# A change to a kernel

A Trainium2 kernel in Tile. Each change is traced through the code before it is run; then its result is given, and at the end why.

## The inputs

From the reference program:

~~~python
D_MODEL = 1024
BATCH = 1
SEQ = 256
DEPTH = 2
HGRN_WIDTH = D_MODEL // 2
HGRN_HEAD_DIM = 128
HGRN_HEADS = HGRN_WIDTH // HGRN_HEAD_DIM
HGRN_CHUNK = 64
HGRN_PROJ = 4 * HGRN_WIDTH
RWKV_WIDTH = D_MODEL // 2
RWKV_HEAD_DIM = 64
RWKV_HEADS = RWKV_WIDTH // RWKV_HEAD_DIM
RWKV_DECAY_LORA = 64
RWKV_AAA_LORA = 64
RWKV_GATE_LORA = 128
RWKV_LN_EPS = 64e-5
RWKV_PROJ = 3 * RWKV_WIDTH + RWKV_DECAY_LORA + RWKV_AAA_LORA + RWKV_GATE_LORA
AR_PROJ = HGRN_PROJ + RWKV_PROJ
ATTN_HEADS = 8
ATTN_HEAD_DIM = D_MODEL // ATTN_HEADS
MOBA_BLOCK = 256
MOBA_TOPK = 3
MOBA_QCHUNK = 64
ROPE_THETA = 10000.0
D_FF = 4 * D_MODEL
PLE_DIM = 256
N_EVEN = (DEPTH + 1) // 2
N_ODD = DEPTH // 2
NORM_EPS = 1e-6
DEPTH_2 = 1
CHUNK = 64
D_MIX = D_MODEL
C_CONV = D_MIX // 4
CONV_WIDTH = 31
N_HEADS = 8
HEAD_DIM = 64
D_ATT = N_HEADS * HEAD_DIM
D_Q_LAT = 256
D_KV_LAT = 128
IDX_HEADS = 8
IDX_DIM = 64
TOPK_MAX = 256
Q_BLOCK = 128
C_POOL = D_MIX // 4
POOL_WINDOWS = (2, 4, 8, 16)
N_GROUPS = 4
def setup_inputs(seed=0):
    out = dict(first_inputs(seed))
    for name, value in second_inputs(seed + 1).items():
        if name != "x":
            out[name + "_2"] = value
    return out
def setup_inputs(seed=0):
    import zlib
    import numpy as np
    out = dict(_drawn_inputs(seed))
    spreads = {}
    factors = {'hgrn_lb': 3.672,
     'hgrn_onorm': 2.802,
     'rwkv_w2': 8.0,
     'rwkv_a2': 3.958,
     'rwkv_kk': 8.0,
     'rwkv_ka': 2.883,
     'rwkv_ln_w': 3.048,
     'rwkv_ln_b': 6.899,
     'q_norm': 8.0,
     'k_norm': 8.0,
     'norm1_g_2': 8.0,
     'conv_b_2': 8.0,
     'conv_ln_g_2': 8.0,
     'conv_ln_b_2': 8.0,
     'q_norm_g_2': 8.0,
     'kv_norm_g_2': 8.0,
     'w_uq_2': 3.973,
     'w_uk_2': 3.839,
     'pool_scale_2': 7.923,
     'norm2_g_2': 6.173,
     'router_g_b_2': 8.0,
     'router_e_b_2': 8.0}
    for name, (base, spread) in spreads.items():
        noise = np.random.default_rng([zlib.crc32(name.encode()), seed]).standard_normal(out[name].shape)
        drawn = base * np.exp(spread * noise) if base else spread * noise
        out[name] = jnp.asarray(drawn.astype(out[name].dtype))
    for name, factor in factors.items():
        out[name] = (out[name] * factor).astype(out[name].dtype)
    return out
~~~

## The kernel

This version passes the check below. Parts that the changes do not touch are left out, as marked.

~~~python
from contextlib import ExitStack
import numpy as np
import concourse.bass as bass
import concourse.tile as tile
from concourse import mybir
from concourse._compat import with_exitstack
F32 = mybir.dt.float32
F32R = mybir.dt.float32r
U8 = mybir.dt.uint8
BF16 = mybir.dt.bfloat16
I32 = mybir.dt.int32
AF = mybir.ActivationFunctionType
ALU = mybir.AluOpType
AX = mybir.AxisListType
PSUM = bass.MemoryType.PSUM
S = 256
D = 1024
KT = 8
# ... lines 19 to 22 left out
def _layout_cols():
    o = 0
    for name, n in (("attn_norm0", 8), ("attn_norm1", 8), ("mlp_norm0", 8), ("mlp_norm1", 8), ("mu", 14),
                    ("w0", 4), ("a0", 4), ("k_k", 4), ("k_a", 4), ("r_k", 4), ("lb", 12), ("norm1_g", 8),
# ... lines 27 to 33 left out
def tile_body(ctx, tc, a, out, stop=None, dbg=None):
    nc = tc.nc
    V, A, G, T = nc.vector, nc.scalar, nc.gpsimd, nc.tensor
    mult, add, sub, amax = ALU.mult, ALU.add, ALU.subtract, ALU.max
    const = ctx.enter_context(tc.tile_pool(name="const", bufs=1))
    keep = ctx.enter_context(tc.tile_pool(name="keep", bufs=1))
    wpool = []
    wsp = []
    w0 = ctx.enter_context(tc.tile_pool(name="w0", bufs=1))
    pa = ctx.enter_context(tc.tile_pool(name="pa", bufs=4, space=PSUM))
# ... lines 44 to 46 left out
    def psb():
        return ppool[0].tile([128, 512], F32, name="pb")
    def psf():
        return ppool[1].tile([128, 512], F32, name="pf")
    def dump(name, ap):
        if dbg is not None and name in dbg:
            nc.sync.dma_start(dbg[name], ap)
    x = keep.tile([128, 2, D], F32, name="x")
    for tb in range(2):
# ... lines 56 to 67 left out
    def row_bcast(pool, name, src, n):
        t = pool.tile([128, n], F32, name=name)
        nc.scalar.dma_start(t, src.partition_broadcast(128))
        return t
    def slab(src, k, n):
        t = wpool[-1].tile([128, k, n], F32, name="w", tag="w", padded_shape=[128, 2048 // n, n])
        nc.sync.dma_start(t, src.rearrange("(k p) n -> p k n", p=128))
        return t
    def split_tile(src, k, n):
        t = wsp[-1].tile([128, 2, k, n], F32R, name="s", tag="s", padded_shape=[128, 2, 1024 // n, n])
        hi, lo = t[:, 0], t[:, 1]
        A.copy(hi, src)
        V.tensor_tensor(lo, src, hi, sub)
        return hi, lo
    def split_rows(src, k, n):
        t = slab(src, k, n)
# ... lines 84 to 89 left out
    def split_cols(src, n):
        t = slab(src, KT, n)
        return [split_tile(t[:, :, c:c + 128], KT, 128) for c in range(0, n, 128)]
# ... lines 93 to 96 left out
    def split(dst, i, src, scale=None, bias=None):
        if scale is None:
            A.copy(dst[0], src)
            V.tensor_tensor(dst[1], src, dst[0], sub)
        else:
            A.activation(dst[0], src, AF.Copy, scale=scale)
            V.scalar_tensor_tensor(dst[1], src, scale, dst[0], op0=mult, op1=sub)
    def pair(name):
        return (w0.tile([128, KT, S], F32R, name=name + "h"), w0.tile([128, KT, S], F32R, name=name + "l"))
    def rsqrt_small(outap, inap, scale, eps):
        n = inap.shape[-1]
        G.tensor_scalar(outap, inap, scale, eps, op0=mult, op1=add)
        G.tensor_tensor(outap, outap, mhalf[:, :n], ALU.pow)
    def token_rstd(name):
        ss = w0.tile([128, 2], F32, name="ss", bufs=2)
        rs = keep.tile([128, 2], F32, name=name)
        for tb in range(2):
            junk = w0.tile([128, D], BF16, name="junk")
            A.activation(junk, x[:, tb, :], AF.Square, accum_out=ss[:, tb:tb + 1])
        rsqrt_small(rs, ss, 1.0 / D, EPS)
        return rs, ss
    def transpose_tokens(src, dst, kts, evac):
        for k0 in range(0, len(kts), 2):
            p = psb()
            for i, kt in enumerate(kts[k0:k0 + 2]):
                for tb in range(2):
                    T.transpose(p[:, i * 256 + tb * 128:i * 256 + tb * 128 + 128], src(tb, kt), ident)
            for i, kt in enumerate(kts[k0:k0 + 2]):
                evac(kt, p[:, i * 256:(i + 1) * 256])
    def alt(i):
        return A if i % 2 else V
    def scaled(i, dst, src, s):
        if i % 2:
            A.activation(dst, src, AF.Copy, scale=s)
        else:
            V.tensor_scalar(dst, src, s, None, op0=mult)
    def plain(i, dst, src):
        if i % 2:
            A.copy(dst, src)
        else:
            V.tensor_copy(dst, src)
    def x_to_features(gain):
        xT = pair("xT")
        def ev(kt, p):
            split((xT[0][:, kt, :], xT[1][:, kt, :]), kt, p, None if gain is None else gain[:, kt:kt + 1])
        transpose_tokens(lambda tb, kt: x[:, tb, kt * 128:(kt + 1) * 128], xT, list(range(KT)), ev)
# ... lines 143 to 149 left out
    def dense_tok(act, nkt, src, ncol, consume):
        for n0 in range(0, ncol, 1024):
# ... lines 152 to 154 left out
            for k0 in range(0, nkt, ks):
                w = split_rows(src[k0 * 128:(k0 + ks) * 128, n0:n0 + nn], ks, nn)
# ... lines 157 to 169 left out
    def dense_tok1(act, nkt, src, consume):
        acc = [psa(), psa()]
        for k0 in range(0, nkt, 4):
            w = slab(src[k0 * 128:(k0 + 4) * 128, :], 4, 512)
# ... lines 174 to 177 left out
        for tb in range(2):
# ... lines 179 to 182 left out
    def mixer0(aT):
        es = ctx.enter_context(ExitStack())
        wpool.append(es.enter_context(tc.tile_pool(name="wp0", bufs=3)))
        ppool.append(es.enter_context(tc.tile_pool(name="pb0", bufs=4, space=PSUM)))
        R = es.enter_context(tc.tile_pool(name="R0", bufs=1))
        RW = es.enter_context(tc.tile_pool(name="R0w", bufs=2))
        def r4(shape, name):
            return R.tile(shape, F32, name=name, tag="r4", bufs=17)
        def h4(shape, name):
            return R.tile(shape, F32, name=name, tag="h4", bufs=8)
        cst = R.tile([128, 642], F32, name="c0")
        nc.scalar.dma_start(cst, a["c0"])
        maskE, maskL, scan0, hind = (cst[:, 0:256], cst[:, 256:384], cst[:, 384:640], cst[:, 640:642])
        lvl = R.tile([128, 15 * 128], U8, name="lvl")
        lvf = wpool[-1].tile([128, 15 * 128], F32, name="lvf", tag="w")
        nc.scalar.dma_start(lvf, a["lvl"])
        V.tensor_copy(lvl, lvf)
        ones64 = R.tile([128, 128], F32, name="ones64")
# ... lines 201 to 205 left out
        g2w = R.tile([128, 512], F32, name="g2w")
        nc.scalar.dma_start(g2w, a["rwkv_g2"])
        rows = row_bcast(R, "rows0", a["rows0"], 1536)
        onorm, ln_w, ln_b = rows[:, 0:512], rows[:, 512:1024], rows[:, 1024:1536]
        omu = R.tile([128, 14], F32, name="omu")
        V.tensor_scalar(omu, col("mu", 0, 14), -1.0, 1.0, op0=mult, op1=add)
        hw0 = R.tile([128, 8], F32, name="hw0")
        V.tensor_scalar(hw0, col("w0", 0, 8), 0.5, None, op0=mult)
        ka2 = R.tile([128, 8], F32, name="ka2")
        V.tensor_scalar(ka2[:, 0:4], col("k_a", 0, 4), 0.5, None, op0=mult)
        V.tensor_scalar(ka2[:, 4:8], col("k_a", 0, 4), -0.5, 1.0, op0=mult, op1=add)
        rkind = R.tile([128, 4, 2], F32, name="rkind")
# ... lines 218 to 221 left out
        lt = R.tile([128, 4, 8], F32, name="lt")
# ... lines 223 to 228 left out
        rs, _ = token_rstd("rs0")
        xn = [r4([128, D], f"xn{tb}") for tb in range(2)]
        for tb in range(2):
            V.tensor_scalar(xn[tb], x[:, tb, :], rs[:, tb:tb + 1], None, op0=mult)
        hT = w0.tile([128, KT, S], F32, name="hT0", tag="xTh")
        transpose_tokens(lambda tb, kt: xn[tb][:, kt * 128:(kt + 1) * 128], hT, list(range(KT)),
                         lambda kt, p: scaled(kt, hT[:, kt, :], p, col("attn_norm0", kt)))
        def proj(c0, use, ps):
            w = slab(a["w_in_ar"][:, c0:c0 + 256], KT, 256)
            for i in range(2):
                p = ps()[:, 0:256]
                mm_feat(p, w, hT, KT, i * 128)
                use(i, p)
        def shifted(dst, p, t):
            e = RW.tile([128, S + 1], F32, name="ext")
# ... lines 244 to 246 left out
        wa = R.tile([128, S], F32, name="wa")
        gd = R.tile([128, S], F32, name="gd")
# ... lines 249 to 267 left out
        for j2 in range(2):
            sq = RW.tile([128, 2, S], F32, name="sq", tag="t2", bufs=4)
# ... lines 270 to 284 left out
        V.tensor_scalar(ta, ta, 0.5, 0.5, op0=mult, op1=add)
# ... lines 286 to 290 left out
        tot = R.tile([128, 8, 2], F32, name="tot")
# ... lines 292 to 298 left out
        pc = R.tile([128, 4], F32, name="pc")
# ... lines 300 to 305 left out
        for m in range(2):
            for h in range(2):
# ... lines 308 to 312 left out
                bd.append(t)
# ... lines 314 to 316 left out
        rh = r4([128, 4, S], "rh")
        V.tensor_tensor(rh, rx, eL, mult)
        V.tensor_tensor(rx, rx, kp, mult)
        bon = R.tile([128, 2, 8], F32, name="bon")
# ... lines 321 to 327 left out
        for m in range(2):
            f = RW.tile([128, 4, 128], F32, name="bkf", tag="t2", bufs=4)
# ... lines 330 to 341 left out
        for b in range(2):
# ... lines 343 to 354 left out
            for j in range(4):
                js = slice(2 * j, 2 * j + 2)
                for m in range(2):
                    p = psb()
                    for h in range(2):
                        for q, r in enumerate((al, rh)):
# ... lines 361 to 370 left out
        for l in range(1, 7):
            for b in range(2):
                for hh in range(2):
                    hs = slice(4 * hh, 4 * hh + 4)
                    Wm = RW.tile([128, 4, 128], F32, name="Wm", bufs=3)
# ... lines 376 to 408 left out
        Sbd = R.tile([128, 4, 128], F32, name="Sbd")
        G.memset(Sbd[0:64, :, 64:128], 0.0)
        G.memset(Sbd[64:128, :, 0:64], 0.0)
        for b in range(2):
            bs = slice(b * 128, b * 128 + 128)
            X = RW.tile([128, 512], F32, name="X", tag="t2", bufs=4)
            SA = RW.tile([128, 512], F32, name="SA", tag="t2", bufs=4)
# ... lines 416 to 441 left out
            for j in range(4):
                if b:
                    T.matmul(py[:, j * 128:(j + 1) * 128], rh[:, j, bs], Sbd[:, j, :], start=True, stop=False,
# ... lines 445 to 450 left out
            st = RW.tile([128, 8, 4], F32, name="st")
            y = RW.tile([128, 512], F32, name="y", tag="t2", bufs=4)
            y2 = RW.tile([128, 512], F32, name="y2", tag="t2", bufs=4)
# ... lines 454 to 485 left out
        for j2 in range(2):
            def useq(i, p):
                th = RW.tile([128, S], F32, name="th")
                A.activation(th, p, AF.Tanh, scale=0.5)
                V.scalar_tensor_tensor(q[:, 2 * j2 + i, :], th, 1.0, p, op0=add, op1=mult)
# ... lines 491 to 495 left out
        def useg(tb, h, p):
            th = RW.tile([128, 512], F32, name="thg", tag="t2", bufs=4)
            A.activation(th, p, AF.Tanh, scale=0.5)
            V.scalar_tensor_tensor(hg[:, tb, :], th, 1.0, p, op0=add, op1=mult)
            G.tensor_tensor(hg[:, tb, :], hg[:, tb, :], onorm, mult)
        dense_tok1(hT, KT, a["w_in_ar"][:, 1024:1536], usev)
        dense_tok1(hT, KT, a["w_in_ar"][:, 1536:2048], useg)
        ST = h4([128, 2, 4, 128], "ST")
        STx = R.tile([128, 4, 128], F32, name="STx")
# ... lines 505 to 551 left out
        for b in range(2):
# ... lines 553 to 558 left out
            st = RW.tile([128, 4, 2], F32, name="hst")
            o = RW.tile([128, 512], F32, name="ho", tag="t2", bufs=4)
# ... lines 561 to 572 left out
        es.close()
    def ffn(l):
        rs, _ = token_rstd(f"rsf{l}")
        rs2 = keep.tile([128, 2], F32, name=f"rsf2{l}")
        G.tensor_tensor(rs2, rs, rs, mult)
# ... lines 578 to 580 left out
        def up(j):
# ... lines 582 to 585 left out
            mm_feat3(p, wu.pop(j), xT, KT)
            r = work.tile([128, S], F32, name="relu")
            A.activation(r, p, AF.Relu)
            u = work.tile([128, S], F32, name="u")
            uh = work.tile([128, S], F32R, name="uh", bufs=3)
            ul = work.tile([128, S], F32R, name="ul", bufs=3)
            V.scalar_tensor_tensor(u, p, 0.0, r, op0=amax, op1=mult)
            A.copy(uh, u)
            G.tensor_tensor(ul, u, uh, sub)
            us[j] = uh, ul
        def down(j):
            if j % 2 == 0:
                for i, w in enumerate(split_rows(a["w_down"][l][j * 128:(j + 2) * 128, :], 2, 1024)):
                    wd[j + i] = w
            w, (uh, ul) = wd.pop(j), us.pop(j)
            for tb in range(2):
                ts = slice(tb * 128, tb * 128 + 128)
                for h in range(2):
                    hs = slice(h * 512, h * 512 + 512)
                    mm3(acc[tb][h], (uh[:, ts], ul[:, ts]), (w[0][:, hs], w[1][:, hs]), j == 0, j == 31)
        up(0)
        for j in range(32):
            if j < 31:
                up(j + 1)
            down(j)
        for h in range(2):
# ... lines 612 to 622 stand in the diff
        ss = work.tile([128, 2, 2], F32, name="pss")
        rh = keep.tile([128, 2], F32, name=f"rh{l}")
        for tb in range(2):
            for h in range(2):
                p = psb()
                for k in range(2):
                    T.matmul(p, pT[:, k, tb * 128:(tb + 1) * 128], w[:, k, h * 512:(h + 1) * 512],
                             start=(k == 0), stop=(k == 1))
                junk = work.tile([128, 512], BF16, name="junk2")
                A.activation(junk, p, AF.Square, accum_out=ss[:, tb, h:h + 1])
                V.tensor_tensor(pg[:, tb, h * 512:(h + 1) * 512], p, gr[:, h * 512:(h + 1) * 512], mult)
# ... lines 634 to 639 stand in the diff
            A.activation(th, p, AF.Tanh, scale=0.5)
            V.scalar_tensor_tensor(th, th, 1.0, pg[:, tb, h * 512:(h + 1) * 512], op0=add, op1=mult)
            xs = x[:, tb, h * 512:(h + 1) * 512]
            V.scalar_tensor_tensor(xs, th, rh[:, tb:tb + 1], xs, op0=mult, op1=add)
        dense_tok(xT, KT, a["ple_gate"][l], D, gate)
    def attention(oT):
        es = ctx.enter_context(ExitStack())
        R = es.enter_context(tc.tile_pool(name="R1", bufs=1))
        RW = es.enter_context(tc.tile_pool(name="R1w", bufs=3))
        rot = R.tile([128, 2, 2, 64], F32, name="rot")
        nc.scalar.dma_start(rot, a["rot"].rearrange("p (a b f) -> p a b f", a=2, b=2))
        cm = R.tile([128, 128], F32, name="cm")
        nc.scalar.dma_start(cm, a["causal"])
        gains = row_bcast(R, "gains", a["qkn"], 256)
        tab = R.tile([128, 2, 2, 2, 128], F32, name="tab")
        for m in range(2):
            for tb in range(2):
                g1, g2 = gains[:, m * 128:m * 128 + 64], gains[:, m * 128 + 64:m * 128 + 128]
                cos, sin = rot[:, 0, tb, :], rot[:, 1, tb, :]
                G.tensor_tensor(tab[:, m, 0, tb, 0:64], g1, cos, mult)
                G.tensor_tensor(tab[:, m, 0, tb, 64:128], g2, cos, mult)
                V.scalar_tensor_tensor(tab[:, m, 1, tb, 0:64], g2, -1.0, sin, op0=mult, op1=mult)
                G.tensor_tensor(tab[:, m, 1, tb, 64:128], g1, sin, mult)
        rs, ss = token_rstd("rs1")
        epsx = R.tile([128, 2], F32, name="epsx")
        G.tensor_scalar(epsx, ss, EPS / D, EPS * EPS, op0=mult, op1=add)
        xT = x_to_features(col("attn_norm1", 0, 8))
        v = R.tile([128, 2, D], F32, name="v")
        qk = {}
        rr = R.tile([128, 2, 2, 8], F32, name="rr")
        def usev(tb, h, p):
            A.activation(v[:, tb, h * 512:(h + 1) * 512], p, AF.Copy, scale=rs[:, tb:tb + 1])
        def useqk(m, half):
            def use(tb, _, p):
                sq = RW.tile([128, 512], F32, name="sq", bufs=2)
# ... lines 675 to 679 left out
                d = qk[m, tb, half] = R.tile([128, 512], F32, name="qk", bufs=6)
# ... lines 681 to 691 left out
        def head(h):
# ... lines 693 to 698 left out
            t = RW.tile([128, 512], F32, name="qkT")
# ... lines 700 to 704 left out
            e = RW.tile([128, 384], F32, name="e")
            st = RW.tile([128, 12], F32, name="ast")
# ... lines 707 to 718 left out
            V.tensor_scalar(e[:, 0:128], e[:, 0:128], st[:, 10:11], None, op0=mult)
            V.tensor_scalar(e[:, 128:384], e[:, 128:384], st[:, 11:12], None, op0=mult)
            p = psb()
            for i, o in enumerate((0, 2, 1)):
                T.transpose(p[:, i * 128:(i + 1) * 128], e[:, o * 128:(o + 1) * 128], ident)
            eT = RW.tile([128, 384], F32, name="eT")
            A.copy(eT, p[:, 0:384])
            p = psb()
            T.matmul(p[:, 0:256], v[:, 0, hs], eT[:, 0:256], start=True, stop=True)
            T.matmul(p[:, 128:256], v[:, 1, hs], eT[:, 256:384], start=False, stop=True, skip_group_check=True)
            split((oT[0][:, h, :], oT[1][:, h, :]), h, p[:, 0:256])
        dense_tok(xT, KT, a["w_qkv"][:, 2048:3072], 1024, usev)
        for half in range(2):
            for m in range(2):
                o = m * 1024 + half * 512
                dense_tok(xT, KT, a["w_qkv"][:, o:o + 512], 512, useqk(m, half))
            for h in range(4):
                head(4 * half + h)
        es.close()
    def modulation(R):
        th = R.tile([128, 8], F32, name="cth")
        cond = R.tile([128, 8, 32], F32, name="cond")
        A.activation(th, col("c", 0, 8), AF.Tanh, scale=0.5)
        V.scalar_tensor_tensor(th, th, 1.0, col("c", 0, 8), op0=add, op1=mult)
        V.tensor_scalar(cond, th[:, :, None].to_broadcast([128, 8, 32]), 0.5, None, op0=mult)
# ... lines 744 to 768 stand in the diff
        return mc.rearrange("p g (s h) i -> p (g s) (h i)", s=2), gates, part
    def second(R, mcf, gates, yT):
# ... lines 771 to 776 stand in the diff
        nc.scalar.dma_start(smallw, a["smallw"])
        w_uq = smallw[:, 0:1024].rearrange("p (k n) -> p k n", k=2)
        w_uk, w_uv = smallw[:, 1024:1536], smallw[:, 1536:2048]
        pool_w = smallw[:, 2048:2304].rearrange("p (i n) -> p i n", i=2)
        c2 = R2.tile([128, 128 + 512], F32, name="c2")
        nc.scalar.dma_start(c2, a["c2"])
# ... lines 783 to 805 stand in the diff
        G.memset(kib[0:64, 1, :], 0.0)
        def use0(i, p):
            if i == 0:
                A.copy(ck, p)
            else:
                V.tensor_copy(kib[0:64, 0, :], p[0:64, :])
                V.tensor_copy(kib[64:128, 1, :], p[64:128, :])
        proj(0, use0)
        qi = R2.tile([128, 4, S], F32, name="qi")
        for j2 in range(2):
            proj(256 + 256 * j2, lambda i, p: plain(i, qi[:, 2 * j2 + i, :], p))
        wf8 = R2.tile([8, S], F32, name="wf8")
        proj(1792, lambda i, p: V.tensor_scalar(wf8, p[0:8, :], 512.0 ** -0.5, None, op0=mult), 1)
        p = psb()
        for tb in range(2):
            T.transpose(p[:, tb * 8:tb * 8 + 8], wf8[:, tb * 128:(tb + 1) * 128], ident[0:8, 0:8])
        wit = R2.tile([128, 2, 8], F32, name="wit")
        V.tensor_copy(wit, p[:, 0:16].rearrange("p (b h) -> p b h", b=2))
        sel = []
        for b in range(2):
            nk = 128 * (b + 1)
            sc = R2.tile([128, nk], F32, name=f"sc{b}")
            for j in range(4):
                p = psb()
                p2 = p[:, 0:2 * nk].rearrange("p (h k) -> p h k", h=2)
                T.matmul(p2, qi[:, j, b * 128:(b + 1) * 128], kib[:, :, 0:nk], start=True, stop=True)
                rel = RW.tile([128, 2, 256], F32, name="rel")
# ... lines 833 to 840 left out
            for r in range(8):
                m8 = RW.tile([128, 8], F32, name="m8")
# ... lines 843 to 845 left out
            sel.append(sc)
        cg = t2([128, 2, S], "cg")
        csq = t2([128, 2, S], "csq")
# ... lines 849 to 852 left out
        rq = R2.tile([128, 2], F32, name="rq")
        p = psb()
        for tb in range(2):
# ... lines 856 to 860 left out
        qT = R2.tile([128, 4, S], F32, name="qT")
# ... lines 862 to 866 left out
        for tb in range(2):
            T.transpose(p[:, tb * 128:(tb + 1) * 128], ck[:, tb * 128:(tb + 1) * 128], ident)
        ks = R2.tile([128, 4], F32, name="ks")
        for tb in range(2):
            junk = RW.tile([128, 128], BF16, name="kj")
            A.activation(junk, p[:, tb * 128:(tb + 1) * 128], AF.Square, accum_out=ks[:, tb:tb + 1])
        rsqrt_small(ks[:, 2:4], ks[:, 0:2], 1.0 / 128, EPS)
        kn = R2.tile([128, 2, 128], F32, name="kn")
        for tb in range(2):
            V.scalar_tensor_tensor(kn[:, tb, :], p[:, tb * 128:(tb + 1) * 128], ks[:, 2 + tb:3 + tb], kvg, op0=mult, op1=mult)
        p = psb()
        for tb in range(2):
            T.transpose(p[:, tb * 128:(tb + 1) * 128], kn[:, tb, :], ident)
        ckT = R2.tile([128, S], F32, name="ckT")
        A.copy(ckT, p[:, 0:256])
        kbd = []
        for j in range(4):
            t = t2([128, 2, S], f"kbd{j}")
            kbd.append(t)
# ... lines 886 to 891 left out
        vv = R2.tile([128, 2, 512], F32, name="vv")
# ... lines 893 to 896 left out
        for j in range(4):
            e = RW.tile([128, 2, 384], F32, name="de")
            for b in range(2):
# ... lines 900 to 904 left out
                st = RW.tile([128, 8], F32, name="dst")
# ... lines 906 to 915 left out
            for i in range(2):
# ... lines 917 to 919 left out
                eT = RW.tile([128, 384], F32, name="deT")
# ... lines 921 to 927 left out
        u = R2.tile([128, 2, 30 + S], F32, name="u")
        G.memset(u[:, :, 0:30], 0.0)
        av = t2([128, 2, S], "av")
        proj(1024, lambda i, p: A.copy(av[:, i, :], p))
        def useg(i, p):
            th = RW.tile([128, S], F32, name="cgt")
            A.activation(th, p, AF.Tanh, scale=0.5)
            V.scalar_tensor_tensor(u[:, i, 30:], th, 1.0, av[:, i, :], op0=add, op1=mult)
        proj(1280, useg)
        ckh = R2.tile([128, 2, 31], F32, name="ckh")
        V.tensor_scalar(ckh, col("conv_k", 0, 62).rearrange("p (i w) -> p i w", i=2), 0.5, None, op0=mult)
        cv = t2([128, 2, S], "cv")
# ... lines 940 to 945 left out
        hln = R2.tile([128, 4], F32, name="hln")
# ... lines 947 to 949 left out
        for tb in range(2):
            for i in range(2):
                T.transpose(p[:, tb * 256 + i * 128:tb * 256 + (i + 1) * 128], cv[:, i, tb * 128:(tb + 1) * 128], ident)
        ct = t2([128, 2, 256], "ct")
        bs_ = R2.tile([128, 2, 6], F32, name="bns")
        mv = R2.tile([128, 2, 4], F32, name="mv")
        for tb in range(2):
# ... lines 957 to 960 left out
        for tb in range(2):
# ... lines 962 to 966 left out
        for i in range(2):
            yh = RW.tile([128, S], F32, name="yh")
            th = RW.tile([128, S], F32, name="cgt")
            V.tensor_scalar(yh, p[:, i * 256:(i + 1) * 256], hln[:, i:i + 1], hln[:, 2 + i:3 + i], op0=mult, op1=add)
            A.activation(th, yh, AF.Tanh)
            V.scalar_tensor_tensor(yh, th, 1.0, yh, op0=add, op1=mult)
            split((yT[0][:, i, :], yT[1][:, i, :]), i, yh)
        pe = R2.tile([128, 2, 16 + S], F32, name="pe")
        s2 = R2.tile([128, 2, 16 + S], F32, name="s2")
        s4 = R2.tile([128, 2, 16 + S], F32, name="s4")
        G.memset(pe[:, :, 0:16], 0.0)
        proj(1536, lambda i, p: plain(i, pe[:, i, 16:], p))
        G.memset(s2[:, :, 0:16], 0.0)
        G.memset(s4[:, :, 0:16], 0.0)
        G.tensor_tensor(s2[:, :, 1:], pe[:, :, 1:], pe[:, :, 0:15 + S], add)
        G.tensor_tensor(s4[:, :, 2:], s2[:, :, 2:], s2[:, :, 0:14 + S], add)
        G.tensor_tensor(s2[:, 1, 4:], s4[:, 1, 4:], s4[:, 1, 0:12 + S], add)
        G.tensor_copy(s2[64:128, 0, :], s4[64:128, 0, :])
        G.tensor_copy(s4[64:128, 1, :], s2[64:128, 1, :])
        G.tensor_tensor(s2[64:128, 1, 8:], s4[64:128, 1, 8:], s4[64:128, 1, 0:8 + S], add)
        pm = t2([128, 2, S], "pm")
        G.tensor_tensor(pm, s2[:, :, 16:], pinv, mult)
        G.tensor_tensor(pm, pm, pe[:, :, 16:], sub)
        for i in range(2):
            p = psb()
# ... lines 992 to 998 stand in the diff
        return es, mixres
    def moe(R, mcf, gates):
        es = ctx.enter_context(ExitStack())
        R3 = es.enter_context(tc.tile_pool(name="R3", bufs=1))
        RW = es.enter_context(tc.tile_pool(name="R3w", bufs=2))
        gs = R3.tile([128, 8], F32, name="gs3")
        V.scalar_tensor_tensor(gs, mcf[:, 4, :], 1.0, col("norm2_g", 0, 8), op0=add, op1=mult)
        sh = mcf[:, 3, :]
        c3 = R3.tile([128, 36 + 128 + 128 + 32 + 32], F32, name="c3")
        nc.scalar.dma_start(c3, a["c3"])
        iota, tri, base32, gbase = c3[:, 0:128], c3[:, 128:256], c3[:, 256:288], c3[:, 288:320]
        rb = row_bcast(R3, "rb", a["router_b"], 36)
        rw = R3.tile([128, 8, 36], F32, name="rw")
        nc.scalar.dma_start(rw, a["router_w"].rearrange("(k p) n -> p k n", p=128))
        rs, _ = token_rstd("rs3")
        xn = R3.tile([128, 2, D], F32, name="xn3")
        for tb in range(2):
            V.tensor_scalar(xn[:, tb, :], x[:, tb, :], rs[:, tb:tb + 1], None, op0=mult)
        hT = w0.tile([128, KT, S], F32, name="hT3", tag="xTh")
        def affine(i, dst, p, kt):
            if i % 2:
                A.activation(dst, p, AF.Identity, scale=gs[:, kt:kt + 1], bias=sh[:, kt:kt + 1])
            else:
                V.tensor_scalar(dst, p, gs[:, kt:kt + 1], sh[:, kt:kt + 1], op0=mult, op1=add)
        transpose_tokens(lambda tb, kt: xn[:, tb, kt * 128:(kt + 1) * 128], hT, list(range(KT)),
                         lambda kt, p: affine(kt, hT[:, kt, :], p, kt))
        lg = R3.tile([128, 2, 36], F32, name="lg")
        p = psb()
        for tb in range(2):
            for k in range(KT):
                T.matmul(p[:, tb * 36:tb * 36 + 36], hT[:, k, tb * 128:(tb + 1) * 128], rw[:, k, :],
                         start=(k == 0), stop=(k == KT - 1))
        V.tensor_tensor(lg, p[:, 0:72].rearrange("p (b n) -> p b n", b=2), rb[:, None, :].to_broadcast([128, 2, 36]), add)
        dump("lg", lg)
        s1 = R3.tile([128, 2, 8], F32, name="s1")
        t4 = R3.tile([128, 2, 4], F32, name="t4")
        go = R3.tile([128, 2, 4], F32, name="go")
        el = R3.tile([128, 2, 8], F32, name="el")
        t32 = R3.tile([128, 2, 32], F32, name="t32")
        oh = R3.tile([128, 2, 2, 8], F32, name="oh")
        cs = R3.tile([128, 2, 8], F32, name="cs")
        OH = R3.tile([128, 2, 2, 32], F32, name="OH")
        M = R3.tile([128, 2, 32], F32, name="M")
        bc = lambda ap, n: ap.to_broadcast([128, 2, n])
        def first_max(dst, src, mx, n):
            V.tensor_reduce(mx, src, AX.X, amax)
            V.tensor_tensor(dst, src, bc(mx, n), ALU.is_equal)
# ... lines 1046 to 1061 left out
        gt = R3.tile([128, 2, 2], F32, name="gt3")
# ... lines 1063 to 1072 left out
        T.matmul(p[:, 32:64], tri, M[:, 1, :], start=True, stop=False)
        T.matmul(p[:, 32:64], ones, M[:, 0, :], start=False, stop=True)
        T.matmul(p[:, 64:96], ones, M[:, 0, :], start=True, stop=False)
        T.matmul(p[:, 64:96], ones, M[:, 1, :], start=False, stop=True)
        rk = R3.tile([128, 3, 32], F32, name="rk")
        V.tensor_copy(rk, p[:, 0:96].rearrange("p (b n) -> p b n", b=3))
        over = R3.tile([128, 2, 32], F32, name="over")
        slot = R3.tile([128, 2, 2], F32, name="slot")
        V.tensor_tensor(t32, rk[:, 0:2, :], base32[:, None, :].to_broadcast([128, 2, 32]), add)
        for r in range(1, 8):
            V.tensor_scalar(over, rk[:, 0:2, :], 32.0 * r, 992.0, op0=ALU.is_ge, op1=mult)
            V.tensor_tensor(t32, t32, over, add)
        for k in range(2):
            V.tensor_tensor(over, t32, OH[:, :, k, :], mult)
            V.tensor_reduce(slot[:, :, k:k + 1], over, AX.X, add)
        dump("slot", slot)
        dump("gt", gt)
        cmax = R3.tile([128, 9], F32, name="cmax")
        cint = R3.tile([128, 1], I32, name="cint")
        V.tensor_reduce(cmax[:, 0:1], rk[:, 2, :], AX.X, amax)
        for r in range(1, 8):
            V.tensor_scalar(cmax[:, r:r + 1], cmax[:, 0:1], 32.0 * r, None, op0=ALU.is_gt)
        V.tensor_reduce(cmax[:, 8:9], cmax[:, 1:8], AX.X, add)
        V.tensor_copy(cint, cmax[:, 8:9])
        more = R3.tile([128, 4], F32, name="more")
        V.tensor_scalar(more, slot.rearrange("p b k -> p (b k)"), -1024.0, None, op0=add)
# ... lines 1099 to 1104 stand in the diff
            o2 = RW.tile([128, 2, 128], F32, name="o2")
            for tb in range(2):
                c0, c1 = sl[:, 2 * tb:2 * tb + 1], sl[:, 2 * tb + 1:2 * tb + 2]
                V.tensor_scalar(oo[:, tb, :], iota, c0, None, op0=ALU.is_equal)
                V.scalar_tensor_tensor(oo[:, tb, :], iota, c1, oo[:, tb, :], op0=ALU.is_equal, op1=add)
                V.tensor_scalar(og[:, tb, :], iota, c0, gt[:, tb, 0:1], op0=ALU.is_equal, op1=mult)
                V.tensor_scalar(o2[:, tb, :], iota, c1, gt[:, tb, 1:2], op0=ALU.is_equal, op1=mult)
                V.tensor_tensor(og[:, tb, :], og[:, tb, :], o2[:, tb, :], add)
            xg = RW.tile([128, 8, 128], F32, name="xg")
            for k0 in range(0, 8, 4):
                p = psb()
                for i in range(4):
                    for tb in range(2):
                        T.matmul(p[:, i * 128:(i + 1) * 128], xn[:, tb, (k0 + i) * 128:(k0 + i + 1) * 128], oo[:, tb, :],
                                 start=(tb == 0), stop=(tb == 1))
                for i in range(4):
                    affine(i, xg[:, k0 + i, :], p[:, i * 128:(i + 1) * 128], k0 + i)
            hp = []
# ... lines 1123 to 1130 stand in the diff
                hp.append(p)
            th = RW.tile([128, 512], F32, name="mth")
            A.activation(th, hp[0], AF.Tanh, scale=0.5)
            V.scalar_tensor_tensor(th, th, 1.0, hp[0], op0=add, op1=mult)
            V.scalar_tensor_tensor(th, th, 0.5, hp[1], op0=mult, op1=mult)
            p = psb()
            for i in range(4):
                T.transpose(p[:, i * 128:(i + 1) * 128], th[:, i * 128:(i + 1) * 128], ident)
            ht = RW.tile([128, 4, 128], F32, name="ht")
            A.copy(ht, p.rearrange("p (i s) -> p i s", i=4))
            p = psb()
            for tb in range(2):
                T.transpose(p[:, tb * 128:(tb + 1) * 128], og[:, tb, :], ident)
            ogT = RW.tile([128, 256], F32, name="ogT")
            A.copy(ogT, p[:, 0:256])
# ... lines 1146 to 1153 stand in the diff
                y = RW.tile([128, 512], F32, name="y3")
                A.copy(y, p)
                for tb in range(2):
                    T.matmul(acc[tb][h], ogT[:, tb * 128:(tb + 1) * 128], y, start=first, stop=last)
# ... lines 1158 to 1169 stand in the diff
        rounds = nc.values_load(cint[0:1, 0:1], min_val=0, max_val=7)
        with tc.If(rounds > 0):
            with tc.For_i(0, rounds, 1):
                with tc.For_i(0, 32, 4) as e0:
                    acc = [[psa() for h in range(2)] for tb in range(2)]
                    es4 = bass.ds(e0, 4)
# ... lines 1176 to 1230 stand in the diff
    def fcol(v):
        return np.ascontiguousarray(v.reshape(-1, 128).T)
    mu = g["rwkv_mu"][0]
    parts = {
        "attn_norm0": fcol(g["attn_norm"][0]), "attn_norm1": fcol(g["attn_norm"][1]),
        "mlp_norm0": fcol(g["mlp_norm"][0]), "mlp_norm1": fcol(g["mlp_norm"][1]),
        "mu": fcol(np.concatenate([mu[1536:1792], mu[512:1024], mu[0:512], mu[1024:1536]])),
        "w0": fcol(g["rwkv_w0"][0]), "a0": fcol(g["rwkv_a0"][0]), "k_k": fcol(g["rwkv_kk"][0]),
        "k_a": fcol(g["rwkv_ka"][0]), "r_k": fcol(g["rwkv_rk"][0]),
        "lb": np.ascontiguousarray(g["hgrn_lb"].reshape(3, 4, 128).transpose(2, 1, 0)).reshape(128, 12),
        "norm1_g": fcol(g["norm1_g_2"][0]), "norm2_g": fcol(g["norm2_g_2"][0]), "cq_g": fcol(g["q_norm_g_2"][0]),
        "conv_k": np.ascontiguousarray(g["conv_k_2"][0].reshape(31, 2, 128).transpose(2, 1, 0)).reshape(128, 62),
        "conv_b": fcol(g["conv_b_2"][0]), "conv_ln_g": fcol(g["conv_ln_g_2"][0]),
        "conv_ln_b": fcol(g["conv_ln_b_2"][0]), "pool_scale": fcol(g["pool_scale_2"][0]), "c": fcol(g["c_2"][0]),
    }
    d = {"x": g["x"][0], "cols": np.concatenate([parts[n] for n in COLS], 1)}
    i = np.arange(128)
    d["ident"] = np.eye(128, dtype=f)
    s, t = i[:, None], i[None, :]
    scan0 = np.broadcast_to((np.arange(S) % 64 != 0), (128, S))
    hind = (i[:, None] // 64 == np.arange(2)[None, :])
    d["c0"] = np.concatenate([s < t, s <= t, s > t, scan0, hind], 1).astype(f)
    up = [((s ^ t) >> l == 1) & (s < t) for l in range(7)]
    d["lvl"] = np.concatenate(up + [m.T for m in up] + [s == t], 1).astype(f)
    lora = np.zeros((128, 2, 512), f)
    lora[0:64, 0] = g["rwkv_w2"][0]
# ... lines 1257 to 1264 left out
    d["ple_proj"], d["ple_norm"], d["ple_gate"] = g["ple_proj"], g["ple_norm"], g["ple_gate"]
# ... lines 1266 to 1276 left out
    d["w_z"] = np.concatenate([w[:, 768:896], ki, ki, w[:, 896:1408], w[:, 512:768], w[:, 0:512], w[:, 1480:1736],
                               w[:, 1472:1480], np.zeros((D, 120), f)], 1)
# ... lines 1279 to 1291 left out
    d["router_w"] = np.concatenate([g["router_g_w_2"][0], g["router_e_w_2"][0].reshape(D, 32)], 1)
# ... lines 1293 to 1297 left out
    d["final_g"] = g["final_g_2"]
    return d
def kernel(**inputs):
# ... lines 1301 to 1306 left out
    for name, v in host(inputs).items():
        v = np.ascontiguousarray(v)
        arrays[f"in_{name}_dram"] = v
        args[name] = nc.dram_tensor(f"in_{name}_dram", v.shape, _mybir.dt.from_np(v.dtype), kind="ExternalInput").ap()
    out = nc.dram_tensor("out_0_dram", (S, D), F32, kind="ExternalOutput").ap()
# ... lines 1312 to 1314 left out
    return r.results[0]["out_0_dram"].reshape(1, S, D)
~~~

## The check

Each version is built for the chip and then run in the instruction-level simulator with its race detector on. The run must end, and the outputs must be finite and agree with the reference within bounds. A version can fail by a data race, a semaphore race, a deadlock, NaN or inf, wrong values, a read of memory that it has not written, or a refusal by the build. The simulator fills memory that was never written with NaN and refuses most reads of bytes that still belong to an earlier tile. Tile gives a tile its slot at its first write; tiles of one tag take their slots in the order in which the code first writes them, while other ready work may be reordered; a deadlock over slots is found when the kernel is built.

## Change 1, to the kernel above

~~~diff
--- before.py
+++ after.py
@@ -612,11 +612,10 @@
             for tb in range(2):
                 xs = x[:, tb, h * 512:(h + 1) * 512]
                 V.scalar_tensor_tensor(xs, acc[tb][h], rs2[:, tb:tb + 1], xs, op0=mult, op1=add)
-    def ple(l):
+    def ple_rows(l):
         pT = work.tile([128, 2, S], F32, name="pT")
         nc.scalar.dma_start(pT, a["pT"][l].rearrange("(k p) t -> p k t", p=128))
-        w = wf.tile([128, 2, D], F32, name="wf", tag="wf")
-        nc.sync.dma_start(w, a["ple_proj"][l].rearrange("(k p) n -> p k n", p=128))
+        w = slab(a["ple_proj"][l], 2, D)
         gr = work.tile([128, D], F32, name="rowb", bufs=1)
         nc.scalar.dma_start(gr, a["ple_norm"][l].partition_broadcast(128))
         pg = work.tile([128, 2, D], F32, name="pg", bufs=1)
@@ -634,6 +633,9 @@
         G.tensor_tensor(rh, ss[:, :, 0], ss[:, :, 1], add)
         rsqrt_small(rh, rh, 1.0 / D, EPS)
         G.tensor_scalar(rh, rh, 0.5, None, op0=mult)
+        return pg, rh
+    def ple(l, rows):
+        pg, rh = rows
         xT = x_to_features(None)
         def gate(tb, h, p):
             th = work.tile([128, 512], F32, name="th")
@@ -744,25 +746,25 @@
         mc = R.tile([128, 3, 4, 4], F32, name="mc")
         gates = [R.tile([128, D], F32, name=f"gate{n}") for n in range(2)]
         def part(g):
-            mb = R.tile([128, 512], F32, name="mb")
+            mb = R.tile([128, 512], F32, name="mb", bufs=2)
             for q in range(4):
                 nc.scalar.dma_start(mb[32 * q:32 * q + 32], a["mod_b"][g * 2048 + q * 512:g * 2048 + q * 512 + 512].partition_broadcast(32))
-            p = psb()
+            p = psf()
             for k in range(KT):
-                w = wf.tile([128, 2048], F32, name="wf", tag="wf")
+                w = wm.tile([128, 2048], F32, name="wm", tag="w")
                 nc.sync.dma_start(w, a["mod_w"][k * 128:(k + 1) * 128, g * 2048:(g + 1) * 2048])
                 for q in range(4):
                     T.matmul(p[32 * q:32 * q + 32, :], cond[:, k, :], w[:, q * 512:(q + 1) * 512],
                              start=(k == 0), stop=(k == KT - 1))
             V.tensor_tensor(mb, p, mb, add)
-            p = psb()
+            p = psf()
             for i in range(4):
                 T.transpose(p[:, i * 128:(i + 1) * 128], mb[:, i * 128:(i + 1) * 128], ident)
             V.tensor_copy(mc[:, g], p.rearrange("p (i q r) -> p q i r", i=4, q=4)[:, :, :, 0])
             for n, (gg, q0) in enumerate(((1, 0), (2, 2))):
                 for i in range(2):
                     if gg == g:
-                        p = psb()
+                        p = psf()
                         T.matmul(p, ident[:, 32 * (q0 + i):32 * (q0 + i) + 1].to_broadcast([128, 128]), mb,
                                  start=True, stop=True)
                         A.copy(gates[n][:, i * 512:(i + 1) * 512], p)
@@ -771,6 +773,8 @@
         es = ctx.enter_context(ExitStack())
         R2 = es.enter_context(tc.tile_pool(name="R2", bufs=1))
         RW = es.enter_context(tc.tile_pool(name="R2w", bufs=2))
+        def t2(shape, name):
+            return R2.tile(shape, F32, name=name, tag="t2", bufs=9)
         gs = R2.tile([128, 8], F32, name="gs")
         V.scalar_tensor_tensor(gs, mcf[:, 1, :], 1.0, col("norm1_g", 0, 8), op0=add, op1=mult)
         smallw = R2.tile([128, 2304], F32, name="smallw")
@@ -783,23 +787,23 @@
         dmask, pinv = c2[:, 0:128], c2[:, 128:640].rearrange("p (i t) -> p i t", i=2)
         kvg = row_bcast(R2, "kvg", a["kv_g"], 128)
         rs, _ = token_rstd("rs2")
-        xn = [wf.tile([128, D], F32, name="xnw", tag="wf") for tb in range(2)]
-        for tb in range(2):
-            V.tensor_scalar(xn[tb], x[:, tb, :], rs[:, tb:tb + 1], None, op0=mult)
+        xn = {}
+        for h in range(2):
+            for tb in range(2):
+                t = xn[tb, h] = t2([128, 2, S], "xn").rearrange("p a b -> p (a b)")
+                V.tensor_scalar(t, x[:, tb, h * 512:(h + 1) * 512], rs[:, tb:tb + 1], None, op0=mult)
         hT = pair("xT")
         def ev(kt, p):
             t = RW.tile([128, S], F32, name="hf")
             V.tensor_scalar(t, p, gs[:, kt:kt + 1], mcf[:, 0, kt:kt + 1], op0=mult, op1=add)
             split((hT[0][:, kt, :], hT[1][:, kt, :]), kt, t)
-        transpose_tokens(lambda tb, kt: xn[tb][:, kt * 128:(kt + 1) * 128], None, list(range(KT)), ev)
+        transpose_tokens(lambda tb, kt: xn[tb, kt // 4][:, kt % 4 * 128:(kt % 4 + 1) * 128], None, list(range(KT)), ev)
         def proj(c0, use, n=2):
             w = split_cols(a["w_z"][:, c0:c0 + 128 * n], 128 * n)
             for i in range(n):
                 p = psb()[:, 0:256]
                 mm_feat3(p, w[i], hT, KT)
                 use(i, p)
-        def t2(shape, name):
-            return R2.tile(shape, F32, name=name, tag="t2", bufs=9)
         ck = R2.tile([128, S], F32, name="ck")
         kib = t2([128, 2, S], "kib")
         G.memset(kib[64:128, 0, :], 0.0)
@@ -992,7 +996,7 @@
             T.matmul(p[:, 0:256], pool_w[:, i, :], pm[:, i, :], start=True, stop=True)
             split((yT[0][:, 6 + i, :], yT[1][:, 6 + i, :]), i, p[:, 0:256], col("pool_scale", i))
         def mixres(tb, h, p):
-            t = work.tile([128, 512], F32, name="th")
+            t = t2([128, 2, S], "mix").rearrange("p a b -> p (a b)")
             hs = slice(h * 512, h * 512 + 512)
             V.tensor_tensor(t, p, gates[0][:, hs], mult)
             V.tensor_tensor(x[:, tb, hs], x[:, tb, hs], t, add)
@@ -1099,6 +1103,15 @@
         sg = R3.tile([128, 8, 4], F32, name="sg")
         V.tensor_tensor(sg, slot.rearrange("p b k -> p (b k)")[:, None, :].to_broadcast([128, 8, 4]),
                         gbase.rearrange("p (g c) -> p g c", g=8), sub)
+        slots = ([(wm, "w")] * 2 + [(we, "w")] * 4 + [(wpool[-1], "w")] * 3 + [(wsp[-1], "s")] * 4
+                 + [(w0, "aTh"), (w0, "aTl"), (w0, "xTl")])
+        turn = [0]
+        def expert(src):
+            pool, tag = slots[turn[0] % len(slots)]
+            turn[0] += 1
+            t = pool.tile([128, 4, 512], F32, name="ew", tag=tag)
+            nc.sync.dma_start(t, src.rearrange("e p n -> p e n"))
+            return t
         def group(sl, w1, w3, w2, acc, first, last):
             oo = RW.tile([128, 2, 128], F32, name="oo")
             og = RW.tile([128, 2, 128], F32, name="og")
@@ -1123,8 +1136,7 @@
             for w in (w1, w3):
                 p = psb()
                 for k in range(KT):
-                    t = wpool[-1].tile([128, 4, 512], F32, name="w", tag="w")
-                    nc.sync.dma_start(t, w[:, k * 128:(k + 1) * 128, :].rearrange("e p n -> p e n"))
+                    t = expert(w[:, k * 128:(k + 1) * 128, :])
                     for e in range(4):
                         T.matmul(p[32 * e:32 * e + 32, :], xg[:, k, 32 * e:32 * e + 32], t[:, e, :],
                                  start=(k == 0), stop=(k == KT - 1))
@@ -1146,8 +1158,7 @@
             for h in range(2):
                 p = psb()
                 for i in range(4):
-                    t = wpool[-1].tile([128, 4, 512], F32, name="w", tag="w")
-                    nc.sync.dma_start(t, w2[:, i * 128:(i + 1) * 128, h * 512:(h + 1) * 512].rearrange("e p n -> p e n"))
+                    t = expert(w2[:, i * 128:(i + 1) * 128, h * 512:(h + 1) * 512])
                     for e in range(4):
                         T.matmul(p[32 * e:32 * e + 32, :], ht[:, i, 32 * e:32 * e + 32], t[:, e, :],
                                  start=(i == 0), stop=(i == 3))
@@ -1158,12 +1169,15 @@
         def add_moe(acc):
             for h in range(2):
                 for tb in range(2):
-                    t = work.tile([128, 512], F32, name="th")
+                    t = RW.tile([128, 512], F32, name="mth")
                     hs = slice(h * 512, h * 512 + 512)
                     V.tensor_tensor(t, acc[tb][h], gates[1][:, hs], mult)
                     V.tensor_tensor(x[:, tb, hs], x[:, tb, hs], t, add)
         acc = [[psa() for h in range(2)] for tb in range(2)]
         for g in range(8):
+            if g == 7:
+                fg = wm.tile([128, D], F32, name="fg", tag="w", padded_shape=[128, 2048])
+                nc.scalar.dma_start(fg, a["final_g"].partition_broadcast(128))
             es4 = slice(4 * g, 4 * g + 4)
             group(sg[:, g, :], a["exp_w1"][es4], a["exp_w3"][es4], a["exp_w2"][es4], acc, g == 0, g == 7)
         add_moe(acc)
@@ -1176,55 +1190,49 @@
                     group(more, a["exp_w1"][es4], a["exp_w3"][es4], a["exp_w2"][es4], acc, True, True)
                     add_moe(acc)
                     V.tensor_scalar(more, more, -128.0, None, op0=add)
-        es.close()
-    def finish():
-        fg = work.tile([128, D], F32, name="rowb", bufs=1)
-        nc.scalar.dma_start(fg, a["final_g"].partition_broadcast(128))
         rs, _ = token_rstd("rs4")
         for tb in range(2):
-            o = work.tile([128, D], F32, name="o")
+            o = RW.tile([128, D], F32, name="xg")
             V.scalar_tensor_tensor(o, x[:, tb, :], rs[:, tb:tb + 1], fg, op0=mult, op1=mult)
             nc.sync.dma_start(out[tb * 128:(tb + 1) * 128, :], o)
+        es.close()
     aT = pair("aT")
     mixer0(aT)
     ppool[:] = [ctx.enter_context(tc.tile_pool(name="pb", bufs=3, space=PSUM)),
                 ctx.enter_context(tc.tile_pool(name="pf", bufs=1, space=PSUM))]
     RM = ctx.enter_context(tc.tile_pool(name="RM", bufs=1, reuse_waits="tile"))
-    ew = ctx.enter_context(ExitStack())
-    wpool.append(ew.enter_context(tc.tile_pool(name="wp", bufs=3, reuse_waits="tile")))
-    wsp.append(ew.enter_context(tc.tile_pool(name="ws", bufs=4, reuse_waits="tile")))
-    wf = ew.enter_context(tc.tile_pool(name="wf", bufs=2, reuse_waits="tile"))
+    wm = ctx.enter_context(tc.tile_pool(name="wm", bufs=2, reuse_waits="tile"))
+    wpool.append(ctx.enter_context(tc.tile_pool(name="wp", bufs=3, reuse_waits="tile")))
+    wsp.append(ctx.enter_context(tc.tile_pool(name="ws", bufs=4, reuse_waits="tile")))
     e1 = ctx.enter_context(ExitStack())
     work = e1.enter_context(tc.tile_pool(name="work1", bufs=2, reuse_waits="tile"))
     dense_tok(aT, KT, a["w_out_ar"], D, residual)
     dump("x1", x)
+    rows = ple_rows(0)
     ffn(0)
     dump("x2", x)
-    ple(0)
+    ple(0, rows)
     dump("x3", x)
+    mcf, gates, part = modulation(RM)
     oT = pair("aT")
     attention(oT)
     dense_tok(oT, KT, a["w_o"], D, residual)
     dump("x4", x)
-    mcf, gates, part = modulation(RM)
+    part(0)
+    rows = ple_rows(1)
     ffn(1)
-    ple(1)
+    ple(1, rows)
     dump("x5", x)
+    part(1)
+    part(2)
     e1.close()
-    part(0)
     yT = pair("aT")
     es, mixres = second(RM, mcf, gates, yT)
-    part(1)
-    part(2)
-    work = es.enter_context(tc.tile_pool(name="work2", bufs=2, reuse_waits="tile"))
     dense_tok(yT, KT, a["w_out2"], D, mixres)
     es.close()
-    ew.close()
     dump("x6", x)
-    work = ctx.enter_context(tc.tile_pool(name="work3", bufs=2, reuse_waits="tile"))
-    wpool.append(ctx.enter_context(tc.tile_pool(name="we", bufs=10, reuse_waits="tile")))
+    we = ctx.enter_context(tc.tile_pool(name="we", bufs=4, reuse_waits="tile"))
     moe(RM, mcf, gates)
-    finish()
 def host(inputs):
     f = np.float32
     g = {k: np.asarray(v) for k, v in inputs.items()}
~~~

### Trace

1. Hunks, in order.
- `ple` splits into `ple_rows(l)` and `ple(l, rows)`; `ple_proj` goes through `slab` (tag "w" of `wp`); `pg`, `rh` are returned.
- `part`: `mb` gets `bufs=2`; PSUM from `psf()` (pool `pf`, one bank); weights from new pool `wm`, tag "w".
- `second`: `t2` moves up; `xn` becomes four [128,512] tiles of tag "t2" (9 slots); `mixres` takes a "t2" tile.
- `moe`: `expert()` rotates over 16 entries: `wm` "w" ×2, `we` "w" ×4, `wp` "w" ×3, `ws` "s" ×4, `w0` "aTh", "aTl", "xTl".
- `add_moe` takes tag "mth"; `fg` is loaded into `wm` "w" at `g == 7`.
- `finish` moves into `moe`; `o` takes tag "xg".
- Driver: `wm`, `wp`, `ws` stay open to the end; `we` drops from 10 slots to 4; `ple_rows`, `modulation`, `part` run earlier; `work2`, `work3` go.

2. `slab(a["ple_proj"][l], 2, D)`: shape [128,2,1024], padded to [128, 2048//1024 = 2, 1024], 8 KiB. The matmuls read `w[:, k, h*512:(h+1)*512]` for k = 0, 1, inside the tile. Its last reader lies in `ple_rows`, ahead of the slabs of `ffn`, so the slot comes back.

3. Does `pg` or `rh` survive `ffn`? `pg` has one slot under its own name; the printed `work` tiles of `ffn` are "relu", "u", "uh", "ul". The `pg` of layer 1 is written after `gate` of `ple(0, rows)` has read that of layer 0. `rh` is `rh0`/`rh1` in `keep`. `ple_rows` reads `pT`, `w`, `gr` and never `x`, so moving it ahead of `ffn` changes no value.

4. One bank for `part`. `p = psf()` accumulates k = 0..7 in four quadrants, `start=(k == 0)`. The Trainium skill, page "PSUM — Partial Sum Buffer", states that the start flag clears written-bits for the bank only on the quadrants written, so the four groups stay independent. `V.tensor_tensor(mb, p, mb, add)` is the last reader; the next `psf()` is written by transposes of `mb`, which follow that add anyway. `V.tensor_copy(mc[:, g], ...)` frees it; for g = 1 and g = 2 two gate tiles follow, each freed by `A.copy`. Each tile's last reader comes before the next tile's first write, so the chain has no cycle. Whether `ffn` uses `psf` lies in lines 582 to 585, left out. Banks: `pa` 4 + `pb` 3 + `pf` 1 = 8.

5. Who writes `mcf` and `gates` before their reads? `part(0)`, `part(1)`, `part(2)` all precede `second`. `mcf[:, 0]`, `mcf[:, 1]` come from g = 0, `mcf[:, 3]` from g = 1, `mcf[:, 4]` from g = 2; `gates[0]` from g = 1, `gates[1]` from g = 2. All are written in time.

6. Tag "t2", 9 slots of 2 KiB. The four `xn` tiles are read by `transpose_tokens`: kt = 0 gives `xn[tb,0][:, 0:128]`, kt = 5 gives `xn[tb,1][:, 128:256]` = x columns 640:768, kt = 7 gives `xn[tb,1][:, 384:512]`. The columns agree with kt·128. These four die before `proj` can run, because `hT` depends on them. "mix" tiles are written after `pm` has been read, and `es` is closed only after `dense_tok(yT, ...)`. Peak use of the tag does not grow.

7. The `expert` rotation. A `group` makes 8 + 8 + 8 = 24 calls. Group g covers turns 24g..24g+23. Group 0: turns 0, 1 and 16, 17 go to `wm`. Group 6: turns 144..167; 144, 145, 160, 161 go to `wm`. `fg` is then traced and needs one of two `wm` slots; turn 160 (w2, h = 0, i = 0) is freed by matmuls of group 6 that do not need `fg`. Group 7: turns 168..191; 176 and 177 (w3, k = 0, 1) go to `wm` with one slot left. Turn 176 waits on the readers of 161, and 177 on those of 176. Those matmuls need only `ht` or `xg` and earlier weights, which stand earlier on the sync queue. `fg` travels on the scalar queue and blocks nothing they need. Slower, but it drains.

8. Borrowed tags. Tile [128,4,512] fp32 is 8 KiB; "s" is 2·1024·4 = 8 KiB; "aTh", "aTl", "xTl" are 8·256·4 = 8 KiB. No tag grows. `yT` (aTh, aTl) is last read by `dense_tok(yT, ...)`; xTl by the `proj` calls of `second`. `hT3` holds "xTh", which is not in the list. An F32 tile filled by a plain DMA needs no cast. Every tile is fully written before its matmuls.

9. The dynamic loop. The body is turns 192..215, indices 0..15 then 0..7. `wm` is asked four times (192, 193, 208, 209) while `fg` lives across the `If`: one free slot, used in turn; each tile's readers precede the next load. `we` is asked 8 times over 4 slots, `wp` 4 times over 3, `ws` 4 times over 4, each `w0` tag once. No tile is held while a later one of its tag is required by its readers. `fg` is written outside the `If` and read after it, on either path. If the builder demanded both `wm` slots for the body, this would be a build deadlock; no printed line shows that, and the Trainium skill does not say.

10. Tag "mth", 2 slots. `th` in `group` dies at the four transposes; the four `add_moe` tiles each die at `V.tensor_tensor(x[...], x[...], t, add)`. Same shape. Each multiply in `add_moe` has one PSUM input, `acc[tb][h]`. Tag "xg": [128,8,128] and [128,1024] are both 4 KiB, and `o` is written after the last group. The output DMAs are traced before `es.close()`.

11. Space. Before `moe`, `wm` replaces `wf` at 16 KiB; `mb` adds 2 KiB; `work2` goes during `second`. `cond` (about 1 KiB) is now live in `attention`. In `moe`: before, `we` 80 KiB plus `work3` ("th" 4, "rowb" 4, "o" 8) = 96 KiB; now `wm` 16 + `wp` 24 + `ws` 32 + `we` 32 = 104 KiB, plus 2 for `mb`: growth of 10 KiB. The printed `R3`/`R3w` tiles come to about 50 KiB, `w0` about 35, `x` 8, `RM` about 13: with 104 that is near 210 KiB by rough sizes. Recounted: `R3w` at two slots: oo 2, og 2, o2 2, xg 8, mth 4, ht 4, ogT 2, y3 4 = 28; `R3`: xn3 8, c3 1.4, rw 1.1, small tiles about 3.5 = 14; `w0` 32 + junk 2 = 34; `RM`: gates 8, mb 4, cond 1, mc 0.2 = 13.2. Sum: 28 + 14 + 34 + 13.2 + 8 + 104 = 201.2 KiB, plus `const`, whose lines are left out. The Trainium skill, page "SBUF — State Buffer", gives about 208 KiB usable, leaving some 6 KiB for `ident`, columns, `ones`, `mhalf`. Tight, and the exact total cannot be formed.

12. Remaining uses of `work` and `wf`: none in the printed lines after `e1.close()`; pools close in stack order.

13. Weighing. No certain fault appears. The possible ones: SBUF room in `moe` (step 11), then a slot deadlock on `wm` (steps 7, 9). The riskiest new access is the `expert` load into `wm` while `fg` holds a slot; it is closed by the `T.matmul(..., t[:, e, :], ...)` directly after each `expert` call, which frees the single remaining slot before the next is needed. The version is expected to pass.

Verdict before the run: it passes the check (chance of passing: 66 in 100).

### Result

The version deadlocked.

~~~text
DeadlockException: Deadlock detected!
Tile ew_10053 (needed by I-9983, BassTileConditionalBlock from kernel.py::1185) is waiting for a slot of tag 'w' of pool 'wm' (bufs=2); only 1 of that tag's slots is held (by fg_9743), but this control-flow block can't start until as many are free as its body uses.
If the tiles on a line above must be live at the same time, raise bufs= for their tag or give some of them another tag.
  line 1320, in kernel: with _tile.TileContext(nc) as tc:
~~~

## Trying a fix

Step 9 named the condition and dismissed it: `fg_9743` holds one of the two slots of `wm` across the `If`, whose body, `ew_10053` included, uses both. The `fg` load at `g == 7` set it off. Dropping the two `wm` entries before the block cures it and keeps that load.

~~~diff
--- before.py
+++ after.py
@@ -1182,4 +1182,5 @@
             group(sg[:, g, :], a["exp_w1"][es4], a["exp_w3"][es4], a["exp_w2"][es4], acc, g == 0, g == 7)
         add_moe(acc)
+        del slots[:2]
         rounds = nc.values_load(cint[0:1, 0:1], min_val=0, max_val=7)
         with tc.If(rounds > 0):
~~~

The body's 24 loads now rotate over 14 entries, none in `wm`, so `fg` may stay live across the block. The `w0` tags, one slot each, are taken twice per body; the first tile's matmuls precede the second load. No pool grows. What remains is a fault that the deadlock hid, such as a race or a wrong value, since no simulation has run yet. Chance of passing: 83 in 100.

The patched version passed the check.

The run confirms that the block is given its slots once its body asks `wm` for none, and that the pools fit; it was not run on a chip. Nothing shown says whether `rounds` exceeded 0, so the body's new rotation may not have been executed. The patch cures the fault and gives up two entries in the rounds block; group 7 keeps all 16. By the message's rule, loading `fg` after the block would also remove this hold, without the early load; that was not run.

## Why change 1 failed

The deciding rule comes from the message alone: a control-flow block whose body allocates every tile of a tag that it uses starts only when as many of that tag's slots are free as its body uses, so taking turns in one of two slots does not count. Here the release waits for the last read, which stands behind the block. Before the change `finish` loaded `fg` after the block, into a `work` tag that the body's `wpool[-1]` loads did not share. The build yields no kernel.

On a chip. The build stops while the instructions are being ordered, so no program exists and nothing reaches a chip.

The trace in hindsight. Step 9 reached the place and closed it wrongly: "one free slot, used in turn; each tile's readers precede the next load." That holds for unrolled code such as group 7 in step 7, and was carried into `tc.If` and `tc.For_i` without asking how a block is given its slots. The step named the alternative, "If the builder demanded both `wm` slots for the body, this would be a build deadlock", and dropped it because no line stated the rule; step 13 then closed the risk with the same straight-line argument.

Step 9 also miscounted `wp`: indices 0 to 15 and then 0 to 7 reach it five times, not four, which does not bear on this fault.

The printed code showed the pattern: `fg` written before the `If`, read after it, in a two-slot tag that the body asked four times. Of the printed tiles in the rotation's tags, only `fg` is live across the block.

Step 11's space worry was no fault: the patched version keeps the same pools and builds.

To carry over. When a tile that lives across a `tc.If` or `tc.For_i` shares a tag with tiles that the block's body allocates, whichever of the two a change adds, count the slots free at entry against those the body uses. Taking turns in one remaining slot can work in unrolled code, where each tile's last read needs no later tile of the tag, but a block whose body allocates two or more tiles of the tag, and does not use the tile that holds the other slot, does not start on it.
